# A change to a kernel

A Trainium2 kernel in raw Bass for eight cores. Each change is traced through the code before it is run; then its result is given, and at the end why.

## The inputs

From the reference program:

~~~python
D_MODEL = 2048
BATCH = 1
SEQ = 8192
DEPTH = 1
DEC_BATCH = 128
DEC_SEQ = 8
PAST_LEN = 8192
HEAD_DIM = 64
N_Q_HEADS = 16
N_KV_HEADS = 4
GROUP = N_Q_HEADS // N_KV_HEADS
ATTN_WIDTH = N_Q_HEADS * HEAD_DIM
KV_WIDTH = N_KV_HEADS * HEAD_DIM
WINDOW = 128
BLOCK = 128
CONV_CH = D_MODEL // 2
CONV_WIDTH = 31
D_FF = 256 * (-(-8 * D_MODEL // (3 * 256)))
ROPE_THETA = 10000.0
LN_EPS = 1e-5
ALPHA = (2 * DEPTH) ** 0.25
BETA = (8 * DEPTH) ** -0.25
ATTN_SCALE = HEAD_DIM ** -0.5
NEG = -1e30
N_IN = ATTN_WIDTH + 2 * KV_WIDTH + 2 * CONV_CH + 2 * D_MODEL
SPLITS = tuple(np.cumsum([ATTN_WIDTH, KV_WIDTH, KV_WIDTH, CONV_CH, CONV_CH, D_MODEL]).tolist())
def setup_inputs(seed: int = 0) -> dict:
    key = jax.random.key(seed)
    ks = jax.random.split(key, 26)
    nbuf = min(WINDOW, PAST_LEN)
    f32 = jnp.float32
    def nrm(k, shape, scale):
        return jax.random.normal(k, shape, f32) * scale
    return {
        "x_prompt": nrm(ks[0], (BATCH, SEQ, D_MODEL), 1.0),
        "x_sample": nrm(ks[1], (DEC_BATCH, DEC_SEQ, D_MODEL), 1.0),
        "c_prompt": nrm(ks[2], (BATCH, D_MODEL), 1.0),
        "c_sample": nrm(ks[3], (DEC_BATCH, D_MODEL), 1.0),
        "cache_k_win": nrm(ks[4], (DEPTH, DEC_BATCH, nbuf, N_KV_HEADS, HEAD_DIM), 1.0),
        "cache_v_win": nrm(ks[5], (DEPTH, DEC_BATCH, nbuf, N_KV_HEADS, HEAD_DIM), 1.0),
        "state_conv": nrm(ks[6], (DEPTH, DEC_BATCH, CONV_WIDTH - 1, CONV_CH), 0.5),
        "w_ada": nrm(ks[7], (DEPTH, D_MODEL, 6 * D_MODEL), 0.5 * D_MODEL ** -0.5),
        "b_ada": nrm(ks[8], (DEPTH, 6 * D_MODEL), 0.1),
        "w_in": nrm(ks[9], (DEPTH, D_MODEL, N_IN), D_MODEL ** -0.5),
        "attn_sinks": nrm(ks[10], (DEPTH, N_Q_HEADS), 0.5),
        "w_dw": nrm(ks[11], (DEPTH, CONV_WIDTH, CONV_CH), CONV_WIDTH ** -0.5),
        "b_dw": nrm(ks[12], (DEPTH, CONV_CH), 0.01),
        "cn_gain": 1.0 + nrm(ks[13], (DEPTH, CONV_CH), 0.01),
        "cn_bias": nrm(ks[14], (DEPTH, CONV_CH), 0.01),
        "w_br_attn": nrm(ks[15], (DEPTH, ATTN_WIDTH, D_MODEL), BETA * ATTN_WIDTH ** -0.5),
        "w_br_conv": nrm(ks[16], (DEPTH, CONV_CH, D_MODEL), BETA * CONV_CH ** -0.5),
        "w_out": nrm(ks[17], (DEPTH, D_MODEL, D_MODEL), BETA * D_MODEL ** -0.5),
        "ln1_gain": 1.0 + nrm(ks[18], (DEPTH, D_MODEL), 0.01),
        "ln1_bias": nrm(ks[19], (DEPTH, D_MODEL), 0.01),
        "w_ffn_gate": nrm(ks[20], (DEPTH, D_MODEL, D_FF), D_MODEL ** -0.5),
        "w_ffn_up": nrm(ks[21], (DEPTH, D_MODEL, D_FF), D_MODEL ** -0.5),
        "w_ffn_down": nrm(ks[22], (DEPTH, D_FF, D_MODEL), BETA * D_FF ** -0.5),
        "ln2_gain": 1.0 + nrm(ks[23], (DEPTH, D_MODEL), 0.01),
        "ln2_bias": nrm(ks[24], (DEPTH, D_MODEL), 0.01),
    }
~~~

## The kernel

This version passes the check below. Parts that the changes do not touch are left out, as marked.

~~~python
import numpy as np
from contextlib import ExitStack
import concourse.bass as bass
import concourse.mybir as mybir
from concourse.bass_utils import run_bass_kernel_spmd
F32 = mybir.dt.float32
BF16 = mybir.dt.bfloat16
AF = mybir.ActivationFunctionType
ALU = mybir.AluOpType
AX = mybir.AxisListType
D = 2048
NCORE = 8
# ... lines 13 to 25 left out
def start_order():
    out, t = [], 0
    for k in range(16):
        out.append(("ada", k % 2, k // 2))
        if k in (1, 3, 4, 6, 7, 9, 10):
            out.append(("T", t))
# ... lines 32 to 36 left out
GIDX = {(i, c): k for k, (i, c) in enumerate([x[1:] for x in glu_order() if x[0] == "glu"])}
CORD = (2, 3, 4, 5, 6, 7)
def pieces():
    def rows(v):
        out = []
        for b in range(8):
            out.append(("ada", v, b))
            if b > 2 and b % 2 == 1:
# ... lines 45 to 64 stand in the diff
    for j in range(16):
        out.append(("br", j))
        if j + 3 < 16:
            out.append(("gate", j + 3))
    return out
def ffn_units(th):
    lo, hi = FT[th]
    if th == 1:
# ... lines 73 to 76 left out
def ring_order():
    out = [("ada", v, b) for kind, v, b in [x for x in start_order() if x[0] == "ada"]]
    out += [("glu", i) for i in range(1, 8)] + [("k",), ("v",)] + [("q", i) for i in range(4)]
    for step in [PRE_A, PRE_B] + PIECES:
        out += [p for p in step if p[0] == "ada"]
    for kind, j in gate_order():
        if kind == "gate":
            out.append(("gate", j))
        elif j % 2 == 0:
            out.append(("brw", j // 2))
    out += [("wo", k) for k in (3, 6, 7)]
    for th in range(3):
        out += [("gu", j) for j in range(*FT[th])]
        out += [("dn", th, n, h) for n in range(4) for h in range(2)] if th < 2 else [("dl", k) for k in (1, 2)]
# ... lines 91 to 94 left out
class Flag:
    def __init__(self, sem, at):
        self.sem, self.at, self.n = sem, at, 0
    def up(self, ins, key=None):
        ins.then_inc(self.sem, 1)
        self.n += 1
        if key is not None:
            self.at[key] = self.n
    def note(self, key):
        self.at[key] = self.n
class Landed:
    def __init__(self, sem, at):
        self.sem, self.at, self.n = sem, at, 0
    def up(self, ins, key=None):
        ins.then_inc(self.sem, 16)
        self.n += 16
        if key is not None:
            self.at[key] = self.n
    def note(self, key):
        self.at[key] = self.n
class Lane:
    def __init__(self, e, flag, final):
        self.e, self.flag, self.final, self.seen = e, flag, final, {}
    def wait_ge(self, flag, key):
        value = flag.at[key] if self.final else flag.at.get(key, 0)
        if value > self.seen.get(id(flag), 0):
            self.seen[id(flag)] = value
            self.e.wait_ge(flag.sem, value)
# ... lines 123 to 125 left out
    def go(self, ins, key=None):
        self.flag.up(ins, key)
    def step(self, ins, key=None):
# ... lines 129 to 131 left out
def emit(nc, at, bank, final):
    def din(name, shape):
        return nc.dram_tensor(name, list(shape), F32, kind="ExternalInput").ap()
    def dout(name, shape):
        return nc.dram_tensor(name, list(shape), F32, kind="ExternalOutput").ap()
    def dtmp(name, shape):
        return nc.dram_tensor(name, list(shape), F32, kind="Internal").ap()
# ... lines 139 to 172 left out
    modD = dtmp("modD", [2, 17, D])
    x1D = dtmp("x1D", [9, 128, D])
    with ExitStack() as st:
        def flag(name):
            return Flag(st.enter_context(nc.semaphore(name)), at.setdefault(name, {}))
        def landed(name):
            return Landed(st.enter_context(nc.semaphore(name)), at.setdefault(name, {}))
        def place(name, shape, dt, off):
            return nc.alloc_sbuf_tensor_at(name, list(shape), dt, offset=off)
        pe_done, act_done, dve_done = flag("pe_done"), flag("act_done"), flag("dve_done")
        ring_in = [landed(f"ring{i}_in") for i in range(NRING)]
        wo_in = {k: landed(f"wo{k}_in") for k in (0, 1, 2, 4, 5)}
        dx_in, du_in, dv_in, dw_in = landed("dx_in"), landed("du_in"), landed("dv_in"), landed("dw_in")
        c_in, b_in, g0_in = landed("c_in"), landed("b_in"), landed("g0_in")
        const_in, ident_in, mask_in, rope_in = landed("const_in"), landed("ident_in"), landed("mask_in"), landed("rope_in")
        state_in, cache_in = landed("state_in"), landed("cache_in")
        xs_in = [landed(f"xs{i}_in") for i in range(2)]
        row_out = landed("row_out")
        gf_out = [landed(f"gf{i}_out") for i in range(2)]
        kv_out, copy_out, y_out = landed("kv_out"), landed("copy_out"), landed("y_out")
        xres_in = [landed(f"xres{i}_in") for i in range(3)]
        x1_out = [landed(f"x1_{i}_out") for i in range(3)]
        gs_in, gp_in, lng_in, g2_in, lng2_in = landed("gs_in"), landed("gp_in"), landed("lng_in"), landed("g2_in"), landed("lng2_in")
        xr_in = [landed(f"xr{t}_in") for t in range(9)]
        quad = [st.enter_context(nc.psum_tensor(f"quad{i}", [128, 2048], F32)) for i in range(2)]
        pair = [quad[i // 2][:, (i % 2) * 1024:(i % 2 + 1) * 1024] for i in range(4)]
        ps = [quad[i // 4][:, (i % 4) * 512:(i % 4 + 1) * 512] for i in range(8)]
        M0 = 16512
        TAB = M0 + 12800
        UT = TAB + 3072
# ... lines 203 to 207 left out
        RO = VO + 5248
        DG = RO + 10240
        MO = DG + 7936
        TM = MO + 1280
# ... lines 212 to 214 left out
        def small(name, shape, dt=F32):
            size = int(np.prod(shape[1:])) * (4 if dt == F32 else 2)
            t = place(name, shape, dt, cur[0])
            cur[0] += -(-size // 32) * 32
            assert cur[0] <= TAB
            return t
        identb = small("identb", [128, 128], BF16)
        onesf = small("onesf", [128, 128])
        csT = small("csT", [128, 16, 17], BF16)
        tW2 = place("tW2", [128, 1024], F32, cur[0])
        mod1 = small("mod1", [128, 2, 16, 17])
        mod2 = small("mod2", [128, 2, 16, 17])
        mod3 = small("mod3", [128, 2, 16, 17])
        bT = small("bT", [128, 6, 16])
        identf = small("identf", [128, 128])
        wdwT = small("wdwT", [128, 8, 31])
        cvT = small("cvT", [128, 8, 3])
        sink = small("sink", [128, 5, 4])
        nsink = small("nsink", [128, 5, 4])
        flg = small("flg", [128, 1])
        eps_t = small("eps_t", [128, 1])
        stats = small("stats", [128, 4, 6])
        mv = small("mv", [128, 2])
        rstd0 = small("rstd0", [128, 2])
        nmr0 = small("nmr0", [128, 2])
# ... lines 240 to 246 stand in the diff
        uT = place("uT", [128, 16, 1280], BF16, UT)
        qT = place("qT", [128, 8, 1152], BF16, QO)
        gluT = place("gluT", [128, 8, 1056], BF16, GLU)
        gs = place("gs", [128, 8, 608], BF16, GS)
        kT = place("kT", [128, 2, 1280], BF16, KO)
        vb = place("vb", [128, 10, 4, 65], BF16, VO)
        rcos = place("rcos", [128, 1280], F32, RO)
        rsin = place("rsin", [128, 1280], F32, RO + 5120)
# ... lines 255 to 259 left out
        diag = place("diag", [128, 31, 128], BF16, DG)
# ... lines 261 to 266 left out
        sq = [place(f"sq{i}", [128, 384], F32, TM + 6656 + 1536 * i) for i in range(2)]
# ... lines 268 to 277 left out
        qs = [place("qs0", [128, 16, 32], BF16, TM + 9728), place("qs1", [128, 16, 32], BF16, RO + 9216)]
# ... lines 279 to 305 left out
        def pool_program(e):
            pool = Lane(e, None, final)
            def load(*key):
# ... lines 309 to 313 left out
                if kind == "ada":
                    src = wa[key[1] * 8 + key[2]]
                elif kind == "glu":
                    src = w1[key[1]]
                elif kind == "k":
                    src = w1[8]
                elif kind == "v":
                    src = w1[9]
                elif kind == "q":
                    src = w1[10 + key[1]]
                elif kind == "gate":
                    src = wgt[key[1]]
                elif kind == "brw":
                    src = wbr[key[1]]
                elif kind == "wo":
                    src = wo[key[1]]
                elif kind == "gu":
                    src = w4[key[1]]
                elif kind == "dn":
# ... lines 333 to 337 left out
            for key in ORDER:
# ... lines 339 to 343 left out
                if key == ("ada", 0, 6):
# ... lines 345 to 370 left out
        def sp_program(e):
            sp = Lane(e, None, final)
            c_in.up(e.dma_start(out=craw[:], in_=cT), "all")
            b_in.up(e.dma_start(out=bT[:], in_=badaT.rearrange("p (v c) -> p v c", v=6)), "all")
            for t in range(10):
                if t == 7:
                    sp.wait_ge(pe_done, ("ada", 1, 7))
                if t >= 2:
                    sp.wait_ge(act_done, ("z", t - 2))
                    sp.wait_ge(xs_in[t % 2], t - 2)
# ... lines 381 to 389 left out
            for i8 in range(8):
                sp.wait_ge(dve_done, ("gf", i8))
                gf_out[i8 % 2].up(e.dma_start(out=cnew[i8], in_=gf[i8 % 2][:, 226:384]), i8)
            sp.wait_ge(dve_done, "kf")
            kv_out.up(e.dma_start(out=knew, in_=kf[:]))
            sp.wait_ge(act_done, "vf")
            kv_out.up(e.dma_start(out=vnew, in_=vf[:]), "all")
# ... lines 397 to 403 stand in the diff
            sp.wait_ge(pe_done, ("gate", 15))
            for t in range(8):
                gs_in.up(e.dma_start(out=g1s[t * 16:(t + 1) * 16, :], in_=modD[0, 1:17, :]), "all")
            sp.wait_ge(wo_in[5], "all")
            lng_in.up(e.dma_start(out=gain1[:], in_=lngb[0:1, :].broadcast_to([128, D])), "gain")
            sp.wait_ge(pe_done, ("br", 15))
            gp_in.up(e.dma_start(out=g1p[:], in_=modD[0, 0:1, :].broadcast_to([128, D])), "all")
            xres_in[1].up(e.dma_start(out=XS[1][:], in_=xin[TILES[1] + 1]), 1)
            sp.wait_ge(lng_in, "gain")
            lng_in.up(e.dma_start(out=bias1[:], in_=lngb[1:2, :].broadcast_to([128, D])), "all")
            xres_in[2].up(e.dma_start(out=XS[2][:], in_=xin[TILES[2] + 1]), 2)
            for p in range(9):
                sp.wait_ge(dve_done, ("x1", p))
                x1_out[p % 3].up(e.dma_start(out=x1D[TILES[p]], in_=XS[p % 3][:]), p)
                if p + 3 < 9:
                    sp.wait_ge(act_done, ("z1", p))
                    sp.wait_ge(x1_out[p % 3], p)
                    xres_in[p % 3].up(e.dma_start(out=XS[p % 3][:], in_=xin[TILES[p + 3] + 1]), p + 3)
            sp.wait_ge(act_done, ("z1", 8))
            sp.wait_ge(pe_done, ("T1", 8))
            for k in range(3):
                sp.wait_ge(x1_out[k], 6 + k)
            sp.wait_ge(pe_done, ("gu", 4))
            g2_in.up(e.dma_start(out=g2p[:], in_=modD[1, 0:1, :].broadcast_to([128, D])))
            for t in range(8):
                g2_in.up(e.dma_start(out=g2s[t * 16:(t + 1) * 16, :], in_=modD[1, 1:17, :]), "all")
            for t in range(9):
                sp.wait_ge(pe_done, ("gu", 5 + t))
                xr_in[t].up(e.dma_start(out=XR[:, t, :], in_=x1D[t]), "all")
            sp.wait_ge(pe_done, ("gu", 20))
# ... lines 434 to 436 left out
            sp.wait_ge(pe_done, ("gu", 43))
            sp.wait_ge(dw_in, "all")
            lng2_in.up(e.dma_start(out=gain2[:], in_=lngb[2:3, :].broadcast_to([128, D])), "gain")
            sp.wait_ge(lng2_in, "gain")
            lng2_in.up(e.dma_start(out=bias2[:], in_=lngb[3:4, :].broadcast_to([128, D])), "all")
            for t in range(9):
                for c in range(2 if t == 8 else 1):
                    cs = slice(c * 1024, c * 1024 + 1024) if t == 8 else slice(0, D)
                    sp.wait_ge(dve_done, ("y", t, c))
                    y_out.up(e.dma_start(out=y_main[t, :, cs], in_=XR[:, t, cs]), "all")
            sp.wait_ge(y_out, "all")
            sp.wait_ge(copy_out, "all")
            sp.wait_ge(kv_out, "all")
            sp.wait_ge(gf_out[0], 6)
            sp.wait_ge(gf_out[1], 7)
        def pe_program(e):
            pe = Lane(e, pe_done, final)
            cursor, holder = {}, {}
            def take(u, among=ALL):
# ... lines 456 to 458 left out
                if b in holder:
                    for reader in (act_done, dve_done):
                        if ("free", holder[b]) in reader.at:
                            pe.wait_ge(reader, ("free", holder[b]))
# ... lines 463 to 465 left out
            def take2(u):
                cursor[ALL] = -(-cursor.get(ALL, 0) // 2) * 2
                b = take(u)
                take(u)
                bank[u] = b
                return b
# ... lines 472 to 482 left out
            def ada_cols(v, b, among):
                r = slot("ada", v, b)[:].rearrange("p (k c) -> p k c", c=256)
                u = ("ada", v, b)
# ... lines 486 to 490 left out
                release("ada", v, b)
            def gate_row(v, q, among):
                u = ("row", v, q)
                p = ps[take(u, among)]
                for b in (2 * q, 2 * q + 1):
                    pe.wait_ge(dve_done, ("free", ("ada", v, b)))
# ... lines 497 to 526 left out
            for item in start_order():
                if item[0] == "ada":
# ... lines 529 to 553 left out
            for kind, *a in glu_order():
                if kind == "T":
                    turn_x(a[0], ALL)
                elif tuple(a) not in ((0, 0), (0, 1)):
# ... lines 558 to 571 left out
            def scores(n):
                kind, b, i = ATT[n]
                p = [ps[take(("S", n, h), (0, 1, 2, 3))] for h in range(4)]
                if kind == "p":
                    for h in range(4):
                        e.matmul(p[h][:, 0:256], lhsT=identb[:], rhs=mk[:, 1 if b == 0 else 0, :], start=True, stop=False)
                    for ab in range(2):
                        for h in range(4):
                            row = slice(32 * h, 32 * h + 32)
                            ins = e.matmul(p[h][:, 0:256], lhsT=qT[row, 2 * i + ab, b * 128:(b + 1) * 128],
                                           rhs=kT[row, ab, b * 128:b * 128 + 256], start=False, stop=(ab == 1))
                else:
# ... lines 584 to 586 left out
                    for h in range(4):
                        s = 4 * b + h
                        for ab in range(2):
                            for g in range(4):
                                row = slice(32 * g, 32 * g + 32)
                                e.matmul(p[h][row, 0:128], lhsT=qs[ab][row, s, :], rhs=kcT[row, ab, s, :], start=False, stop=(ab == 1), skip_group_check=True)
                                ins = e.matmul(p[h][row, 128:256], lhsT=qs[ab][row, s, :], rhs=kT[row, ab, 1152:1280], start=False, stop=(ab == 1),
# ... lines 594 to 603 left out
            def values(n):
# ... lines 605 to 607 left out
                pe.wait_ge(act_done, ("free", ("PT", n)))
                for h in range(4):
# ... lines 610 to 613 left out
                    else:
                        s = 4 * b + h
                        for g in range(4):
                            row = slice(32 * g, 32 * g + 32)
                            e.matmul(p[row, h * 65:(h + 1) * 65], lhsT=PT[:, h, 0, row], rhs=vcb[:, s, g, :], start=True, stop=False)
                            ins = e.matmul(p[row, h * 65:(h + 1) * 65], lhsT=PT[:, h, 1, row], rhs=vb[:, 9, g, :], start=False, stop=True)
# ... lines 620 to 627 left out
                else:
                    for h in range(4):
                        for half in range(2):
                            ins = e.transpose(out=pv[half * 64:(half + 1) * 64, h * 128:(h + 1) * 128], in_=Ob[:, h * 64:(h + 1) * 64], identity=identb[:])
                pe_done.up(ins, u)
            def conv(i8, c, h):
                u = ("conv", i8, c)
                if h == 0:
# ... lines 636 to 645 stand in the diff
                        ins = e.matmul(p[:, 256:384], lhsT=diag[:, w, :], rhs=gs[:, i8, w * 16:w * 16 + 128], start=False, stop=(w == 30),
                                       skip_group_check=True)
                pe_done.up(ins, (*u, h))
            for v, b in [a[1:] for a in PRE_A]:
                ada_cols(v, b, (4, 5))
            pe.wait_ge(rope_in, "all")
            pe.wait_ge(mask_in, "all")
# ... lines 653 to 677 stand in the diff
            turn_o(NU - 1)
            for kind, j in gate_order():
                if kind == "gate":
                    r = slot("gate", j)[:].rearrange("p (k c) -> p k c", c=256)
                    for w in range(2):
                        for c, (lo, hi) in enumerate(CH):
                            u = ("gate", j, w, c)
                            group(ps[take(u)][:, 0:384], [(r[:, kc, w * 128:(w + 1) * 128], uT[:, kc, lo:hi]) for kc in range(16)], u)
                    release("gate", j)
                    pe_done.note(("gate", j))
                    if j == 0:
                        pe.wait_ge(dve_done, "sums")
# ... lines 690 to 694 left out
                else:
                    r = slot("brw", j // 2)[:].rearrange("p (j k c) -> p j k c", j=2, c=128)
                    pe.wait_ge(dve_done, ("free", ("OT", NU - 1)))
# ... lines 698 to 708 left out
            for p, t in enumerate(TILES):
                for n2 in range(2):
                    u = ("wo", p, n2)
                    b0 = take2(u)
                    pe.wait_ge(dve_done, ("merged", 15, 2 if t >= 6 else (1 if t >= 3 else 0)))
                    for n in (2 * n2, 2 * n2 + 1):
# ... lines 715 to 723 left out
                    if n2 == 0 and p >= 2:
# ... lines 725 to 727 left out
            for th in range(3):
                lo, hi = FT[th]
                for item in ffn_units(th):
                    if item in ("T7", "T8"):
                        turn_x1(int(item[1]))
                        continue
# ... lines 734 to 744 left out
                if th < 2:
                    for n in range(4):
                        ra, rb = slot("dn", th, n, 0), slot("dn", th, n, 1)
                        for t in range(9):
                            u = ("dn", th, n, t)
# ... lines 750 to 752 left out
                        release("dn", th, n, 0)
                        release("dn", th, n, 1)
                    pe_done.note(("down", th))
                else:
                    def last(u, b0, kcs, n2, t):
                        for n in (2 * n2, 2 * n2 + 1):
                            for kc in kcs:
                                k = kc // 2
                                if k == 0:
                                    pe.wait_ge(dx_in, "all")
                                    r = dxR
                                elif k == 3:
                                    pe.wait_ge(du_in, "all")
                                    r = duR
                                elif k == 4:
                                    pe.wait_ge(dv_in, "all")
                                    r = dvR
                                elif k == 5:
                                    pe.wait_ge(dw_in, "all")
                                    r = dwR
                                else:
                                    r = slot("dl", k)
                                c0 = (kc % 2) * 2048 + n * 512
                                ins = e.matmul(ps[b0 + n % 2], lhsT=hT[:, kc, t * 128:(t + 1) * 128], rhs=r[:, c0:c0 + 512], start=(kc == 0), stop=(kc == 11))
                        if kcs[-1] == 11:
                            pe_done.up(ins, u)
# ... lines 779 to 786 stand in the diff
                act.wait_ge(pe_done, u)
                return ps[bank.get(u, 0)]
            act.wait_ge(c_in, "all")
            act.go(e.activation(out=csT[:].rearrange("p k c -> p (k c)"), in_=craw[:], func=AF.Silu), "silu")
            def z0(t):
                act.wait_ge(dve_done, ("aggr", t))
                act.go(e.activation(out=rstd0[:, t % 2:t % 2 + 1], in_=mv[:, 1:2], func=AF.Sqrt, bias=eps_t[:, 0:1], scale=1.0), ("root", t))
                act.wait_ge(dve_done, ("nmr", t))
# ... lines 795 to 797 left out
            def turned0(t):
                u = ("T0", t, 0)
                p = psum(u)
                act.go(e.activation(out=uT[:, 0:8, t * 128:(t + 1) * 128], in_=p[:].bitcast(BF16).rearrange("p (k c) -> p k c", c=128), func=AF.Copy), ("free", u))
# ... lines 802 to 808 left out
            for kind, *a in glu_order():
                if kind == "T":
# ... lines 811 to 814 left out
                    continue
# ... lines 816 to 824 left out
                act.go(e.activation(out=sgt[k % 2][:, 0:hi - lo], in_=p[:, 0:hi - lo], func=AF.Sigmoid), ("free", u))
# ... lines 826 to 829 left out
            for t in range(10):
# ... lines 831 to 834 left out
                act.go(e.activation(out=vb[:, t, :, 0:64], in_=p[:, 0:256].rearrange("p (h d) -> p h d", h=4), func=AF.Copy), ("free", u))
                act_done.note(("v", t))
            def exps(n):
                m = n % 2
                act.wait_ge(dve_done, ("negm", n))
                for h in range(4):
                    p = ps[bank.get(("S", n, h), 0)]
                    act.go(e.activation(out=P[m][:, h, :], in_=p[:, 0:256], func=AF.Exp, bias=sx[:, m, 1, h:h + 1], scale=0.125), ("free", ("S", n, h)))
                act_done.note(("exp", n))
                act.go(e.activation(out=sx[:, m, 4, :], in_=sx[:, m, 2, :], func=AF.Exp), ("esk", n))
            def conv(i8, c):
                k = SEQ.index((i8, c))
# ... lines 847 to 860 stand in the diff
                act.go(e.activation(out=PT[:].rearrange("p h k q -> p (h k q)"), in_=p[:].bitcast(BF16), func=AF.Copy), ("free", u))
                if n + 1 < NU:
# ... lines 863 to 869 stand in the diff
                for w in range(2):
                    for c in range(3):
                        u = ("gate", j, w, c)
                        if j >= 3:
                            act.wait_ge(dve_done, ("merged", j - 3, c))
                        p = psum(u)
                        act.go(e.activation(out=sg[j % 3][:, w, c * 384:(c + 1) * 384], in_=p[:, 0:384], func=AF.Sigmoid), ("free", u))
# ... lines 877 to 904 left out
            def turned1(p):
# ... lines 906 to 910 left out
                for k8 in range(8):
                    kc = 8 + k8
                    act.go(e.activation(out=mergedT[:, t, kc, :], in_=pv[:, k8, :], func=AF.Identity, bias=mod2[:, 0, kc, 0:1], scale=mod2[:, 1, kc, 0:1]), ("free", u))
# ... lines 914 to 921 left out
            for th in range(3):
                for item in ffn_units(th):
                    if item in ("T7", "T8"):
                        turned1(int(item[1]))
                        continue
# ... lines 927 to 934 left out
                    act.go(e.activation(out=(tA if k % 2 == 0 else tB)[:], in_=p[:, 0:384], func=AF.Silu), ("free", u))
# ... lines 936 to 940 left out
        def dve_program(e):
# ... lines 942 to 951 left out
            def ada_cols(v, b):
                u = ("ada", v, b)
                dst, src, row = {0: (mod1, 0, 0), 1: (mod1, 1, 1), 2: (mod3, 0, 4), 3: (mod2, 0, 2), 4: (mod2, 1, 3), 5: (mod3, 1, 5)}[v]
                p = psum(u)
                dve.go(e.tensor_tensor(out=dst[:, src, 2 * b:2 * b + 2, :], in0=p[:, 0:64].rearrange("p (j c) -> p j c", j=2)[:, :, 0:17],
                                       in1=bT[:, row, 2 * b:2 * b + 2].unsqueeze(2).to_broadcast([128, 2, 17]), op=ALU.add), ("free", u))
            def turned0(t):
                u = ("T0", t, 1)
                p = psum(u)
                dve.go(e.tensor_copy(out=uT[:, 8:16, t * 128:(t + 1) * 128], in_=p[:].bitcast(BF16).rearrange("p (k c) -> p k c", c=128)), ("free", u))
# ... lines 962 to 971 left out
            def modulate(g, kc):
                if kc == 0:
                    dve.wait_ge(act_done, ("free", ("T0", 8 if g else 6, 0)))
# ... lines 975 to 977 left out
            def modulate_s():
                dve.wait_ge(act_done, ("free", ("T0", 9, 0)))
# ... lines 980 to 983 left out
            ready, turned = [], 0
            for item in start_order():
                if item[0] == "ada":
                    ada_cols(item[1], item[2])
                    if item[1] == 1:
                        ready += [2 * item[2], 2 * item[2] + 1]
# ... lines 990 to 995 left out
                if turned == 7:
                    for kc in ready:
                        modulate(0, kc)
                    ready = []
            dve.wait_ge(const_in, "all")
            dve.go(e.tensor_scalar(out=nsink[:], in0=sink[:], scalar1=-1.0, scalar2=None, op0=ALU.mult))
            def glu(i8, c):
# ... lines 1003 to 1007 left out
                if c < 2:
                    dve.go(e.tensor_tensor(out=gluT[:, i8, lo - 96:hi - 96], in0=p[:, 0:hi - lo], in1=sgt[k % 2][:, 0:hi - lo], op=ALU.mult), ("free", u))
# ... lines 1010 to 1012 left out
                else:
                    if i8 >= 2:
                        dve.wait_ge(gf_out[i8 % 2], i8 - 2)
                    dve.step(e.tensor_tensor(out=gf[i8 % 2][:], in0=p[:, 0:384], in1=sgt[k % 2][:, 0:384], op=ALU.mult), ("free", u))
# ... lines 1017 to 1032 left out
            for kind, *a in glu_order():
# ... lines 1034 to 1043 left out
                else:
                    glu(*a)
                    if tuple(a) == (1, 0):
                        stat(7)
                    if tuple(a) == (2, 2) or a[0] > 3 or tuple(a) == (3, 2):
# ... lines 1049 to 1051 left out
            def rope(name, i, c, lo, hi, dst_a, dst_b, fp):
                n = hi - lo
                ua, ub = (name, i, c, 0), (name, i, c, 1)
                pa = psum(ua)
                dve.step(e.tensor_tensor(out=rt[0][:, 0:n], in0=pa[:, 0:n], in1=rcos[:, lo:hi], op=ALU.mult))
                dve.go(e.tensor_tensor(out=rt[1][:, 0:n], in0=pa[:, 0:n], in1=rsin[:, lo:hi], op=ALU.mult), ("free", ua))
                pb = psum(ub)
                dve.go(e.tensor_tensor(out=rt[2][:, 0:n], in0=pb[:, 0:n], in1=rsin[:, lo:hi], op=ALU.mult))
                dve.go(e.tensor_tensor(out=rt[3][:, 0:n], in0=pb[:, 0:n], in1=rcos[:, lo:hi], op=ALU.mult), ("free", ub))
                dve.step(e.tensor_tensor(out=dst_a, in0=rt[0][:, 0:n], in1=rt[2][:, 0:n], op=ALU.subtract))
                dve.go(e.tensor_tensor(out=dst_b, in0=rt[3][:, 0:n], in1=rt[1][:, 0:n], op=ALU.add), ("rope", name, i, c))
                if fp:
                    dve.go(e.tensor_tensor(out=kf[:, 0, :], in0=rt[0][:, n - 256:n], in1=rt[2][:, n - 256:n], op=ALU.subtract))
                    dve.go(e.tensor_tensor(out=kf[:, 1, :], in0=rt[3][:, n - 256:n], in1=rt[1][:, n - 256:n], op=ALU.add), "kf")
            for c, (lo, hi) in enumerate(KCH):
                rope("k", None, c, lo, hi, kT[:, 0, lo:hi], kT[:, 1, lo:hi], c == 2)
                tap(1 if c < 2 else 8)
                taps = taps[1 if c < 2 else 8:]
            def diagonal(i8, h):
# ... lines 1071 to 1077 stand in the diff
            dve.wait_ge(gf_out[1], 7)
            for i in range(4):
                for c, (lo, hi) in enumerate(CH):
                    rope("q", i, c, lo, hi, qT[:, 2 * i, lo - 128:hi - 128], qT[:, 2 * i + 1, lo - 128:hi - 128], False)
                    if i < 3 or c == 0:
                        tap(1)
                        taps = taps[1:]
                if i == 1:
                    dve.wait_ge(ident_in, "ident")
                    dve.wait_ge(kv_out, "all")
                if 1 <= i < 3:
                    diagonal(CORD[0], i - 1)
            assert not taps
            dve.fence()
            for ab in range(2):
                dve.go(e.tensor_copy(out=qs[ab][:].rearrange("p s (i t) -> p i t s", i=4),
                                     in_=qT[:, :, 1024:1152].rearrange("p (i a) (t s) -> p a i t s", a=2, s=16)[:, ab, :, :, :]), "qs")
# ... lines 1095 to 1103 left out
            def norm(n):
# ... lines 1105 to 1110 left out
                dve.step(e.tensor_tensor(out=Ob[:].rearrange("p (h d) -> p h d", h=4), in0=p[:, :, 0:64],
                                         in1=sx[:, m, 5, :].unsqueeze(2).to_broadcast([128, 4, 64]), op=ALU.mult), ("free", u))
            def turned_o(n):
# ... lines 1114 to 1116 left out
                if kind == "p":
                    dve.go(e.tensor_copy(out=qT[:, 2 * i:2 * i + 2, b * 128:(b + 1) * 128], in_=pv[:, 0:256].rearrange("p (g q) -> p g q", g=2)), ("free", u))
                else:
                    dst = qT[:, :, 1024:1152].rearrange("p (i g) (t s) -> p g i t s", g=2, s=16)
                    src = pv[:, 0:512].rearrange("p (h g x i t) -> p h g x i t", h=4, g=2, x=2, i=4)
                    for x in range(2):
                        half = slice(64 * x, 64 * x + 64)
                        for g in range(2):
                            dve.go(e.tensor_copy(out=dst[half, g, :, :, 4 * b:4 * b + 4].rearrange("p i t h -> p h i t"), in_=src[half, :, g, x, :, :]), ("free", u))
            def sums(i8, c):
                k = SEQ.index((i8, c))
                dve.wait_ge(act_done, ("sq", k))
                if FIRST[c] == (i8, c):
                    dve.step(e.tensor_copy(out=ysum[:, c, :], in_=Y[:, i8, c, :]))
                    dve.go(e.tensor_copy(out=ysq[:, c, :], in_=sq[k % 2][:]), ("sum", k))
                else:
                    dve.step(e.tensor_tensor(out=ysum[:, c, :], in0=ysum[:, c, :], in1=Y[:, i8, c, :], op=ALU.add))
                    dve.go(e.tensor_tensor(out=ysq[:, c, :], in0=ysq[:, c, :], in1=sq[k % 2][:], op=ALU.add), ("sum", k))
            dve.wait_ge(mask_in, "all")
# ... lines 1136 to 1171 stand in the diff
            dve_done.note("sums")
            turned_o(NU - 1)
            for c in range(3):
                pm = psum(("stat", c, 0))
                dve.step(e.tensor_copy(out=cm[:, c, :], in_=pm[:, 0:384]), ("free", ("stat", c, 0)))
                dve.step(e.tensor_tensor(out=cr[:, c, :], in0=cm[:, c, :], in1=cm[:, c, :], op=ALU.mult))
                pq = psum(("stat", c, 1))
                dve.step(e.tensor_tensor(out=cr[:, c, :], in0=pq[:, 0:384], in1=cr[:, c, :], op=ALU.subtract), ("free", ("stat", c, 1)))
                dve_done.note(("cvar", c))
            for c in range(3):
                dve.wait_ge(act_done, ("croot", c))
                dve.go(e.reciprocal(out=cr[:, c, :], in_=cr[:, c, :]))
                for i8 in range(8):
                    dve.step(e.tensor_tensor(out=Y[:, i8, c, :], in0=Y[:, i8, c, :], in1=cm[:, c, :], op=ALU.subtract))
                    dve.step(e.tensor_tensor(out=Y[:, i8, c, :], in0=Y[:, i8, c, :], in1=cr[:, c, :], op=ALU.mult), ("cnorm", c, i8))
            dve.wait_ge(act_done, ("convT", 2, 7))
            dve.wait_ge(row_out, (1, 3))
            for j in range(16):
                for c in range(3):
                    ua, uc = ("br", j, c, 0), ("br", j, c, 1)
                    pa = psum(ua)
                    dve.wait_ge(act_done, ("free", ("gate", j, 1, c)))
                    dve.step(e.tensor_tensor(out=tA[:], in0=pa[:, 0:384], in1=sg[j % 3][:, 0, c * 384:(c + 1) * 384], op=ALU.mult), ("free", ua))
                    pc = psum(uc)
                    dve.go(e.tensor_tensor(out=tB[:], in0=pc[:, 0:384], in1=sg[j % 3][:, 1, c * 384:(c + 1) * 384], op=ALU.mult), ("free", uc))
                    dve.step(e.tensor_tensor(out=mergedT[:, 3 * c:3 * c + 3, j, :], in0=tA[:].rearrange("p (t c) -> p t c", t=3),
                                             in1=tB[:].rearrange("p (t c) -> p t c", t=3), op=ALU.add), ("merged", j, c))
            def resid(u, n2, G, X, tw, col, first, key):
                dve.wait_ge(pe_done, u)
                p = pair[bank.get(u, 0) // 2]
                cs = slice(n2 * 1024, (n2 + 1) * 1024)
                dve.step(e.tensor_tensor(out=tw[:], in0=p[:], in1=G[:, cs], op=ALU.mult), ("free", u))
# ... lines 1204 to 1230 left out
            def turned1(p):
                t = TILES[p]
                for half in range(2 if t == 8 else 1):
# ... lines 1234 to 1236 left out
                    if t < 8:
                        for k8 in range(8):
                            kc = k0 + k8
                            dve.go(e.tensor_scalar(out=mergedT[:, t, kc, :], in0=pv[:, k8, :], scalar1=mod2[:, 1, kc, 0:1], scalar2=mod2[:, 0, kc, 0:1],
                                                   op0=ALU.mult, op1=ALU.add), ("free", u))
                    else:
                        v = tW1[:].rearrange("p (k t s) -> p k t s", t=8, s=16)
                        dve.step(e.tensor_tensor(out=v, in0=pv.rearrange("p k (t s) -> p k t s", s=16),
                                                 in1=mod2[:, 1, k0:k0 + 8, 1:17].unsqueeze(2).to_broadcast([128, 8, 8, 16]), op=ALU.mult), ("free", u))
# ... lines 1246 to 1248 left out
            for p in range(9):
# ... lines 1250 to 1252 left out
                for n2 in range(2):
                    resid(("wo", p, n2), n2, g1s if t == 8 else g1p, XS[p % 3], tW1, rs[:, p % 2, n2:n2 + 1], ALPHA, ("A1", p, n2))
                    if n2 == 0 and p > 0:
                        before1(p - 1)
                    if n2 == 1 and p > 0:
# ... lines 1258 to 1265 left out
            def mult(j, c):
                k = FIDX[(j, c)]
                u = ("gu", j, c, 1)
                dve.wait_ge(act_done, ("free", ("gu", j, c, 0)))
                p = psum(u)
                jj = j % 16
                dve.go(e.tensor_tensor(out=hT[:, jj, c * 384:(c + 1) * 384], in0=p[:, 0:384], in1=(tA if k % 2 == 0 else tB)[:], op=ALU.mult), ("free", u))
                dve_done.note(("hT*", k))
                dve_done.note(("hT", j, c))
            for th in range(3):
                lo, hi = FT[th]
                for item in ffn_units(th):
                    if item == "T8":
                        turned1(8)
                    elif item != "T7":
                        mult(*item)
                if th < 2:
                    if th == 0:
                        dve.wait_ge(g2_in, "all")
                    for n in range(4):
                        cs = slice(n * 512, (n + 1) * 512)
                        for t in range(9):
                            u = ("dn", th, n, t)
# ... lines 1289 to 1291 left out
                            dve.step(e.tensor_tensor(out=tW[:], in0=p[:], in1=(g2s if t == 8 else g2p)[:, cs], op=ALU.mult), ("free", u))
# ... lines 1293 to 1308 left out
            for t in range(9):
                for n2 in range(2):
                    resid(("dn", 2, n2, t), n2, g2s if t == 8 else g2p, XR[:, t, :], tW2, rs[:, t % 2, n2:n2 + 1], 1.0, ("A3", t, n2))
                    if n2 == 0 and t > 0:
# ... lines 1313 to 1322 left out
def build_nc():
    at, bank = {}, {}
    emit(bass.Bass("TRN2", target_bir_lowering=False), at, bank, False)
    nc = bass.Bass("TRN2", target_bir_lowering=False)
    emit(nc, at, bank, True)
# ... lines 1328 to 1331 left out
def _tile_units(units):
    parts = []
    for W in units:
        K = W.shape[0]
        parts.append(W.reshape(K // 128, 128, 128).transpose(1, 0, 2).reshape(128, -1))
# ... lines 1337 to 1342 left out
def kernel(x_prompt, x_sample, c_prompt, c_sample, cache_k_win, cache_v_win, state_conv,
# ... lines 1344 to 1354 left out
    qs = [np.concatenate([qcols[:, i, 0:32].reshape(-1), qcols[:, i, 32:64].reshape(-1)]) for i in range(4)]
    w1 = np.stack([_tile_w(w_in0[:, cols], 256)[0] for cols in glu + [ks, np.arange(1280, 1536)] + qs])
# ... lines 1357 to 1368 left out
    ba = f(b_ada)[0].reshape(6, D)
    badaT = ba[[0, 1, 3, 4, 2, 5]].reshape(6, 16, 128).transpose(2, 0, 1).reshape(128, 96)
# ... lines 1371 to 1390 left out
    for c in range(NCORE):
# ... lines 1392 to 1405 left out
        in_maps.append({k: np.ascontiguousarray(v, dtype=np.float32) for k, v in m.items()})
# ... lines 1407 to 1424 left out
    return tuple(np.ascontiguousarray(a).astype(np.float32) for a in out)
~~~

## The check

Each version is built for the chip and then run in the instruction-level simulator with its race detector on. The run must end, and the outputs must be finite and agree with the reference within bounds. A version can fail by a data race, a semaphore race, a deadlock, NaN or inf, wrong values, a read of memory that it has not written, or a refusal by the build. The simulator fills memory that was never written with NaN and refuses most reads of bytes that still belong to an earlier tile. The race detector takes semaphore waits and drains, with what follows from them, as order. Queue order serves between TensorE's matmuls and transposes, except in the row-tile case below; on another engine it does not order a compute instruction's write after an earlier compute instruction's read, whatever the distance. It also counts as data races, when nothing orders them, two engines on one PSUM bank and 32-partition quadrant, reads included; two matmuls from different row tiles of one tiling mode into one bank and quadrant; and two Pool instructions in which different Q7 cores both read or both write the same 16 partitions, the cores being counted from each operand's start partition. A wait on an engine's compute instruction covers its earlier compute instructions. Most reads of SBUF or PSUM bytes last written under another tensor's name are refused, padding included.

## Change 1, to the kernel above

~~~diff
--- before.py
+++ after.py
@@ -45,20 +45,21 @@
                 out.append(("row", v, b // 2 - 1))
         return out
     late = rows(2) + [("ada", v, 0) for v in (3, 4)] + [("row", 2, 3)] + [("ada", v, b) for b in range(1, 8) for v in (3, 4)] + rows(5) + [("row", 5, 3)]
-    conv = [("conv", i8, c, h) for i8 in CORD for c in range(3) for h in range(2)]
-    steps = [late[0:2], conv[0:2]]
-    late, conv = late[2:], conv[2:]
-    for n in (2, 2, 2, 2):
+    conv = [("conv", i8, c, h) for i8 in CORD for c in range(3) for h in range(4)]
+    steps = [late[0:2], conv[0:8]]
+    late, conv = late[2:], conv[8:]
+    for n in (4, 4, 4, 4):
         steps.append(conv[:n] + late[:2])
         late, conv = late[2:], conv[n:]
     nl, nc = len(late), len(conv)
     for n in range(32):
         steps.append(conv[nc * n // 32:nc * (n + 1) // 32] + late[nl * n // 32:nl * (n + 1) // 32])
+    free = [x for x in steps[2:] if not any(kind == "conv" and a[2] == 3 for kind, *a in x)]
     for k in range(6):
-        steps[2 + k].append(("sq", k // 3, k % 3, 1))
+        free[k].append(("sq", k // 3, k % 3, 3))
     return steps
 PRE_A, PRE_B, *PIECES = pieces()
-SEQ = [tuple(a[0:2]) for step in [PRE_B] + PIECES for kind, *a in step if kind in ("conv", "sq") and a[2] == 1]
+SEQ = [tuple(a[0:2]) for step in [PRE_B] + PIECES for kind, *a in step if kind in ("conv", "sq") and a[2] == 3]
 FIRST = {c: [x for x in SEQ if x[1] == c][0] for c in range(3)}
 def gate_order():
     out = [("gate", 0), ("gate", 1), ("gate", 2)]
@@ -240,7 +241,7 @@
         sx = small("sx", [128, 2, 6, 4])
         rs = small("rs", [128, 2, 4])
         ln = small("ln", [128, 2, 12])
-        rowq = place("rowq", [17, 512], F32, TAB)
+        rowq = [place("rowq0", [17, 512], F32, TAB), small("rowq1", [17, 512])]
         tA = place("tA", [128, 384], F32, TAB)
         tB = place("tB", [128, 384], F32, TAB + 1536)
         tW = place("tW", [128, 512], F32, TAB)
@@ -397,7 +398,7 @@
             for g in range(2):
                 for q in range(4):
                     sp.wait_ge(dve_done, ("row", g, q))
-                    row_out.up(e.dma_start(out=modD[g, :, q * 512:(q + 1) * 512], in_=rowq[:]), (g, q))
+                    row_out.up(e.dma_start(out=modD[g, :, q * 512:(q + 1) * 512], in_=rowq[q % 2][:]), (g, q))
             sp.wait_ge(row_out, (1, 3))
             sp.wait_ge(act_done, ("convT", 2, 7))
             xres_in[0].up(e.dma_start(out=XS[0][:], in_=xin[9]), 0)
@@ -636,10 +637,10 @@
                     p = ps[take(u, (6, 7))]
                 else:
                     p = ps[bank[u]]
-                pe.wait_ge(dve_done, ("diag", i8, h))
+                pe.wait_ge(dve_done, ("diag", i8, h // 2))
                 npc = 384 if c < 2 else 256
                 c0 = CH[c][0] - 126
-                for w in range(16 * h, 31 if h else 16):
+                for w in range(8 * h, min(31, 8 * h + 8)):
                     ins = e.matmul(p[:, 0:npc], lhsT=diag[:, w, :], rhs=gluT[:, i8, c0 + w:c0 + w + npc], start=(w == 0), stop=(w == 30),
                                    skip_group_check=True)
                     if c == 2:
@@ -653,25 +654,26 @@
             pe.wait_ge(cache_in, "all")
             pe.wait_ge(state_in, "all")
             pe.wait_ge(act_done, ("v", 9))
+            for i8, c, h in [a[1:] for a in PRE_B[0:4]]:
+                conv(i8, c, h)
             pe.wait_ge(dve_done, "qs")
             scores(0)
-            for i8, c, h in [a[1:] for a in PRE_B]:
+            for i8, c, h in [a[1:] for a in PRE_B[4:8]]:
                 conv(i8, c, h)
             for n in range(NU):
                 if n + 1 < NU:
                     scores(n + 1)
                 turn_p(n)
+                for kind, *a in PIECES[n]:
+                    if kind == "conv":
+                        conv(*a)
                 if n > 0:
                     pe.wait_ge(dve_done, ("free", ("O", n - 1)))
                     turn_o(n - 1)
                 for kind, *a in PIECES[n]:
-                    if kind == "conv":
-                        conv(*a)
-                    elif kind == "sq":
-                        continue
-                    elif kind == "row":
+                    if kind == "row":
                         gate_row(*a, (4,))
-                    else:
+                    elif kind == "ada":
                         ada_cols(*a, (4,))
                 values(n)
             pe.wait_ge(dve_done, ("free", ("O", NU - 1)))
@@ -779,8 +781,16 @@
                     for t in range(9):
                         pe.wait_ge(dve_done, ("hT", 42, t // 3))
                         pe.wait_ge(dve_done, ("hT", 43, t // 3))
-                        for n2 in range(2):
-                            last(("dn", 2, n2, t), take2(("dn", 2, n2, t)), range(0, 12), n2, t)
+                        ua, ub = ("dn", 2, 0, t), ("dn", 2, 1, t)
+                        if t == 0:
+                            ba, bb = take2(ua), take2(ub)
+                            last(ua, ba, range(0, 10), 0, t)
+                            last(ub, bb, range(0, 6), 1, t)
+                            last(ua, ba, range(10, 12), 0, t)
+                            last(ub, bb, range(6, 12), 1, t)
+                        else:
+                            last(ua, take2(ua), range(0, 12), 0, t)
+                            last(ub, take2(ub), range(0, 12), 1, t)
         def act_program(e):
             act = Lane(e, act_done, final)
             def psum(u):
@@ -847,14 +857,16 @@
                 if i8 < 2:
                     act.wait_ge(dve_done, ("cvd", i8))
                 else:
-                    act.wait_ge(pe_done, ("conv", i8, c, 1))
+                    act.wait_ge(pe_done, ("conv", i8, c, 3))
                     p = ps[bank.get(("conv", i8, c), 0)]
                     act.go(e.activation(out=Y[:, i8, c, :], in_=p[:, 0:384], func=AF.Identity, bias=cvT[:, i8, 0:1], scale=1.0), ("free", ("conv", i8, c)))
                 if k >= 2:
                     act.wait_ge(dve_done, ("sum", k - 2))
                 act.step(e.activation(out=sq[k % 2][:], in_=Y[:, i8, c, :], func=AF.Square), ("sq", k))
+            act.wait_ge(dve_done, "qs")
+            conv(*PRE_B[3][1:3])
             exps(0)
-            later = [(a[0], a[1]) for kind, *a in PRE_B if a[2] == 1]
+            later = [PRE_B[7][1:3]]
             for n in range(NU):
                 u = ("PT", n)
                 p = psum(u)
@@ -863,7 +875,7 @@
                     exps(n + 1)
                 for i8, c in later:
                     conv(i8, c)
-                later = [(a[0], a[1]) for kind, *a in PIECES[n] if kind in ("conv", "sq") and a[2] == 1]
+                later = [(a[0], a[1]) for kind, *a in PIECES[n] if kind in ("conv", "sq") and a[2] == 3]
             for i8, c in later:
                 conv(i8, c)
             def gate(j):
@@ -1071,7 +1083,7 @@
                 lo, hi = (0, 16) if h == 0 else (16, 31)
                 at = CORD.index(i8)
                 if at > 0:
-                    dve.wait_ge(pe_done, ("conv", CORD[at - 1], 2, h))
+                    dve.wait_ge(pe_done, ("conv", CORD[at - 1], 2, 2 * h + 1))
                 dve.go(e.tensor_tensor(out=diag[:, lo:hi, :], in0=identb[:].unsqueeze(1).to_broadcast([128, hi - lo, 128]),
                                        in1=wdwT[:, i8, lo:hi].unsqueeze(2).to_broadcast([128, hi - lo, 128]), op=ALU.mult), ("diag", i8, h))
             dve.wait_ge(gf_out[0], 6)
@@ -1136,36 +1148,34 @@
             for v, b in [a[1:] for a in PRE_A]:
                 ada_cols(v, b)
             biggest(0)
-            older, later = [], [(a[0], a[1]) for kind, *a in PRE_B if a[2] == 1]
+            older, later = [PRE_B[3][1:3]], [PRE_B[7][1:3]]
             for n in range(NU):
                 if n > 0:
                     norm(n - 1)
                 if n + 1 < NU:
                     biggest(n + 1)
+                for i8, c in older:
+                    sums(i8, c)
+                older, later = later, [(a[0], a[1]) for kind, *a in PIECES[n] if kind in ("conv", "sq") and a[2] == 3]
+                for kind, *a in PIECES[n]:
+                    if kind == "conv" and a[1] == 2 and a[2] == 1 and a[0] != CORD[-1]:
+                        diagonal(a[0] + 1, 0)
                 if n > 0:
                     turned_o(n - 1)
-                ready, older, later = older, later, []
                 for kind, *a in PIECES[n]:
                     if kind == "row":
                         u = ("row", *a)
                         g, q = a[0] // 4, a[1]
-                        if g + q > 0:
-                            dve.wait_ge(row_out, (g, q - 1) if q > 0 else (0, 3))
+                        if g > 0 or q > 1:
+                            dve.wait_ge(row_out, (g, q - 2) if q > 1 else (g - 1, q + 2))
                         p = psum(u)
-                        dve.go(e.tensor_copy(out=rowq[:], in_=p[0:17, :]), ("free", u))
+                        dve.go(e.tensor_copy(out=rowq[q % 2][:], in_=p[0:17, :]), ("free", u))
                         dve_done.note(("row", g, q))
                     elif kind == "ada":
                         ada_cols(*a)
-                    elif kind == "sq":
-                        later.append((a[0], a[1]))
-                    elif kind == "conv":
-                        i8, c, h = a
-                        if c == 2 and i8 != CORD[-1]:
-                            diagonal(CORD[CORD.index(i8) + 1], h)
-                        if h == 1:
-                            later.append((i8, c))
-                for i8, c in ready:
-                    sums(i8, c)
+                for kind, *a in PIECES[n]:
+                    if kind == "conv" and a[1] == 2 and a[2] == 3 and a[0] != CORD[-1]:
+                        diagonal(a[0] + 1, 1)
             norm(NU - 1)
             for i8, c in older + later:
                 sums(i8, c)
~~~

### Trace

1. The hunks, in order.
 - `pieces()`: conv goes from 2 to 4 parts per (i8, c). PRE_B takes 8 conv parts, the next four steps take 4 each, and 32 steps share the rest. "sq" entries move to six steps that hold no part 3.
 - `SEQ` keys on part 3.
 - `rowq` becomes two buffers: rowq0 at TAB, and rowq1 from `small`, 2048 bytes.
 - SP stores from `rowq[q % 2]`.
 - PE conv: waits on diag `h // 2`, with taps 8h to min(31, 8h+8).
 - PE main loop: conv goes before turn_o, and PRE_B is split around scores(0).
 - PE last down: at t=0 the two units interleave.
 - ACT: one conv before exps(0), and `later` changes.
 - DVE diagonal: waits on part 2h+1.
 - DVE main loop: sums and diagonal(.,0) move before turned_o, diagonal(.,1) comes last, and row waits are two back.

2. Piece counts. CORD has 6 entries, so conv = 6·3·4 = 72 parts. PRE_B takes 8: (2,0,0..3), (2,1,0..3). Each of the next four steps takes 4: (2,2), (3,0), (3,1), (3,2). That leaves 72−8−16 = 48 over 32 steps: boundaries 48n//32 = 0,1,3,4,6,..., so steps hold 1,2,1,2 parts. `free` draws on steps[2:], that is PIECES. steps[0] = late[0:2], steps[1] = conv[0:8], and `PRE_A, PRE_B, *PIECES` matches. PIECES[0..3] each contain a part 3, so free starts in the later 32.
 Offsets within the 48: part 3 sits at offset 3 mod 4. Step pair m covers offsets 3m (one) and 3m+1, 3m+2 (two). The cycle of 12 offsets over 8 steps is {0},{1,2},{3},{4,5},{6},{7,8},{9},{10,11}. Part 3 lies in {3},{7,8},{10,11}, so 5 of each 8 steps are free, 20 in all, and six exist. No step holds two part 3s, so each piece yields at most one entry in `later`. PIECES has 36 entries; NU must be 36 as before (4+32), unchanged in count.

3. SEQ order versus the consumers. SEQ: (2,0),(2,1),(2,2),(3,0),(3,1),(3,2), then the 32 steps. Free step indices in the 32: 0,1,3,4,6,8. Part 3s at 2,5,7,10... k=0..5 gives sq (0,0),(0,1),(0,2),(1,0),(1,1),(1,2). ACT runs conv in order: (2,0), then PRE_B[7] = (2,1), then per piece, identical to SEQ. DVE sums: older=[(2,0)], later=[(2,1)], shifting one list per n, same order. Count of SEQ: 18+6 = 24. FIRST[c] is the first by c: (2,0),(2,1),(2,2), consistent.

4. Can the sq[k%2] chain deadlock between ACT and DVE? ACT conv for index k waits `("sum", k-2)`. ACT order: conv(SEQ0), exps(0), then for each n: PT(n), exps(n+1), conv of `later`. At n=0 that is SEQ1; at n=1, PIECES[0]'s part 3, SEQ2, needing ("sum",0). DVE at n=0: biggest(1), then sums(older = SEQ0), needing ("sq",0), issued before exps(0). At n=1 DVE does norm(0), biggest(2), sums(SEQ1), needing ("sq",1), which ACT issues at its n=0 after exps(1). ACT's exps(1) needs negm 1, from DVE biggest(1) at n=0. ACT n=1: exps(2) needs biggest(2), which precedes sums(SEQ1). SEQ2 at ACT n=1 needs ("sum",0) from DVE n=0. No cycle here. In general DVE at n sums the piece of n−2, whose ACT conv runs at ACT n−1, after exps(n), which needs biggest(n) from DVE n−1. The wait holds.

5. PE against DVE. PE at n: scores(n+1), turn_p(n), conv of PIECES[n], wait ("free",("O",n-1)), turn_o(n-1), rows/ada, values(n). scores(n+1) takes S banks, freed by exps(n). turn_p(n) follows ACT exp(n). Conv on banks (6,7): part 0 takes a bank freed by ACT's evacuation two convs back.
 Does conv at n need a diag that DVE issues only later? diagonal(i8+1, 0) is issued at DVE n when the piece has (i8,2,1); diagonal(i8+1,1) when it has (i8,2,3). PIECES[0] holds (2,2,0..3), so DVE n=0 issues diag(3,0) before turned_o and diag(3,1) at the end. PE n=1 runs (3,0,0..3), needing diag(3,0) and diag(3,1), both from DVE n=0. DVE n=0's end passes its row/ada, whose psum waits on PE's n=0 ada, which come before values(0) and before PE n=1. DVE at n=0 needs PE conv (2,2,1) from n=0. No cycle.
 PIECES[3] holds (3,2,0..3), so diag(4,·) comes at DVE n=3. In the 32 steps, can one piece hold (i,2,3) and (i+1,0,0)? i=4 ends at offset 11, i=5 begins at 12: pair {10,11} then {12}, so they fall in separate steps. Likewise 23/24 and 35/36. Piece {10,11} holds (4,2,2),(4,2,3); part (4,2,1), offset 9, is in {9}. Then (5,0,0) in the next step needs diag(5,0), issued at DVE of {9}. Offset 14, part (5,0,2), lies in step {13,14}, two steps after {10,11}; diag(5,1) was issued in step {10,11}. No cycle.

6. Does diagonal(i8+1,0) overwrite taps still being read? It waits `("conv", CORD[at-1], 2, 2*h+1)`. h=0 writes diag 0..15, read by parts 0 (0..7) and 1 (8..15), so it waits part 1 of c=2. h=1 writes 16..30, read by parts 2 and 3, so it waits part 3. `min(31, 8h+8)` for h=3 gives 24..30. start at w==0 and stop at w==30 are intact. Each part ends with `pe_done.up(ins, (*u,h))`, so key ("conv",i8,c,3) exists. `a[0]+1` equals the next CORD entry. The prologue `diagonal(CORD[0], i-1)` for i=1,2 has at=0, no wait.

7. Start and has_written: in c==2 the second region 256:384 uses start=False while part 0, w=0 supplies the clear. The bank stays with the unit across four parts. With (6,7) held, does another start=True in that bank fall in between? Rows and ada use (4,), scores 0..3. The turn_p/turn_o/values banks are in unseen lines, but they cannot have been in 6 or 7 previously either, as half-done convs already spanned steps.

8. PRE_B before the qs wait: PE runs (2,0,0..3) before `pe.wait_ge(dve_done,"qs")`. It needs diag(2,·), issued in q-rope trips 1 and 2, before qs, and gluT from earlier. ACT waits qs, then conv(2,0): Y and sq writes. Y and sq lie over earlier buffers: sq at TM+6656..TM+9728; qs0 begins at TM+9728. Y's location is omitted. The added ACT wait on "qs" covers all earlier DVE work, which includes the rope readers. Readers of that space by PE: PE's q projections were consumed by DVE before qs, so PE's earlier instructions are covered through DVE's waits. PRE_A's ada precede these convs and the conv wait on PE covers them too. Formerly ACT reached Y only after exps(0), whose negm wait followed DVE `mask_in` and biggest(0). What lies in lines 1095-1103 between qs and norm is unseen, perhaps the vb ones or sink work; PE kf/vf stores to kv_out were waited by DVE at i==1. So ACT inherits kv_out, gf_out[0] 6 and gf_out[1] 7 through qs.

9. rowq1 via `small`: 17 rows, 2048 bytes. `assert cur[0] <= TAB`, with M0 = 16512 and a 12800-byte region. The sum: identb 256, onesf 512, csT 544, mod1/2/3 6528, bT 384, identf 512, wdwT 992, cvT 96, sink and nsink 192, flg and eps_t 64, stats 96, mv, rstd0 and nmr0 96, sx 192, rs 32, ln 96: 10592. With rowq1 it is 12640, under 12800 by 160. The build keeps it.

10. The row chain, with semaphore values. `row_out` is one semaphore, +16 per store. Rows run (0,0),(0,1),(0,2),... giving 16, 32, 48. The old code had `if g + q > 0: dve.wait_ge(row_out, (g, q - 1)...)`, so store q was issued only after store q−1 had landed. Now DVE copies (0,0) into rowq0 and (0,1) into rowq1 with no wait on row_out. SP does `sp.wait_ge(dve_done, ("row", g, q))` then the store, for each; nothing in that loop waits on row_out. So the stores of (0,0) and (0,1) can be in flight together.
 DVE then waits row_out ≥ 16 before overwriting rowq0 for (0,2). Does anything force the 16 to come from the first store? Each store adds through up to 16 engine parts; the Trainium skill's DMA page says two DMAs in flight sharing a semaphore let a later one's early completions fill the count. The gap of several pieces between rows is time, not a wait. Could DVE have observed store (0,0) otherwise? No other wait on row_out stands before (1,3). The wait at 16 can thus be met by increments of either store, and the same recurs at 32, 48 and on. The neighbouring gf_out, xs_in and x1_out are each split per buffer; row_out is not.

11. The last down hunk: at t=0, ua and ub hold two separate bank pairs, with kc 0..9, then 0..5, then 10..11, then 6..11. start at kc==0 and stop at kc==11 each occur once per bank, and `pe_done.up` fires only when kcs ends at 11, ua first. Waiting readers see the same order.

12. The piece order, the diag waits and the space all close. The row_out wait is unordered on every run, since no printed line separates consecutive stores. The forecast is a semaphore race at DVE's wait for row_out ≥ 16 before the copy of row (0,2); the rowq0 overwrite is its consequence.

Verdict before the run: it fails with a semaphore race (chance of passing: 5 in 100).

### Result

The version failed with a semaphore race.

~~~text
SemaphoreRace: DVE (I-18156) waits for semaphore $127 row_out >= 16, which can be met by SP (I-661) (incremented it to 16) and also by SP (I-663) (incremented it to 32): on hardware the wait may pass after either.
~~~

## Trying a fix

Step 10 found this fault. DVE I-18156 is the wait before the copy of row (0,2); SP I-661 and I-663 are the stores of (0,0) and (0,1), taking row_out to 16 and 32. Each buffer needs its own count, and the final waits need both.

~~~diff
--- before.py
+++ after.py
@@ -189,5 +189,5 @@
         state_in, cache_in = landed("state_in"), landed("cache_in")
         xs_in = [landed(f"xs{i}_in") for i in range(2)]
-        row_out = landed("row_out")
+        row_out, row0_out = landed("row_out"), landed("row0_out")
         gf_out = [landed(f"gf{i}_out") for i in range(2)]
         kv_out, copy_out, y_out = landed("kv_out"), landed("copy_out"), landed("y_out")
@@ -399,5 +399,6 @@
                 for q in range(4):
                     sp.wait_ge(dve_done, ("row", g, q))
-                    row_out.up(e.dma_start(out=modD[g, :, q * 512:(q + 1) * 512], in_=rowq[q % 2][:]), (g, q))
+                    (row_out if q % 2 else row0_out).up(e.dma_start(out=modD[g, :, q * 512:(q + 1) * 512], in_=rowq[q % 2][:]), (g, q))
+            sp.wait_ge(row0_out, (1, 2))
             sp.wait_ge(row_out, (1, 3))
             sp.wait_ge(act_done, ("convT", 2, 7))
@@ -1168,5 +1169,5 @@
                         g, q = a[0] // 4, a[1]
                         if g > 0 or q > 1:
-                            dve.wait_ge(row_out, (g, q - 2) if q > 1 else (g - 1, q + 2))
+                            dve.wait_ge(row_out if q % 2 else row0_out, (g, q - 2) if q > 1 else (g - 1, q + 2))
                         p = psum(u)
                         dve.go(e.tensor_copy(out=rowq[q % 2][:], in_=p[0:17, :]), ("free", u))
@@ -1196,4 +1197,5 @@
                     dve.step(e.tensor_tensor(out=Y[:, i8, c, :], in0=Y[:, i8, c, :], in1=cr[:, c, :], op=ALU.mult), ("cnorm", c, i8))
             dve.wait_ge(act_done, ("convT", 2, 7))
+            dve.wait_ge(row0_out, (1, 2))
             dve.wait_ge(row_out, (1, 3))
             for j in range(16):
~~~

Each count now gets its next store only after DVE has waited for the previous store of that buffer, so its waits at 16, 32 and 48 have one source. Both final waits reach 64 and cover all eight stores before modD is read or tA reuses TAB. One semaphore is added and no SBUF. The risk is a second fault hidden by this one, likely around the earlier Y and sq writes, whose placement is partly unseen. Chance of passing: 84 in 100.

The patched version passed the check.

The run confirms the cause and the split; it was not run on a chip. The patch cures the fault: each buffer keeps its own count, and refills stay two stores back, so the overlap of neighbouring stores is kept. It costs one semaphore and no part of the change. The feared second fault around Y and sq did not show. No printed line has the same slip, and no hunk was tested alone.

## Why change 1 failed

A wait for an intermediate count shows that the stores it counts have landed only when every store on that semaphore that it does not count is ordered after the wait, or after the stores that it counts. Here the store of (0,1) is ordered after neither, as the message reports. The Trainium skill's DMA page gives the reason: the 16 increments of one DMA do not arrive as one. Each engine that the DMA uses adds 1 when its data has landed, and for a DMA issued from SP the sequencer adds the rest at once. Formerly DVE waited for store q−1 before refilling the one `rowq`, and SP issued store q only after that refill. On a chip rowq0 could be refilled while its store still reads it, putting wrong rows in `modD` (not run).

The trace in hindsight. The forecast before the first run was right, and step 10 decided it. Steps 2 and 9 hold when recounted: 36 pieces, 20 free steps among the 32, and 10592 bytes, or 12640 with rowq1. Step 8 is false at "PE kf/vf stores to kv_out": SP issues those stores. Steps 7 and 8 rested partly on left-out lines (other PSUM banks, Y's place). The patched version settles these doubts for the checker.

To carry over. When a DMA staging buffer is doubled and its refill wait moves two stores back, check whether a store that the wait does not count can now be in flight together with one that it counts, on one semaphore; if so, the count no longer shows which store has landed.
